# A change to a kernel

A Trainium2 kernel in raw Bass. Each change is traced through the code before it is run; then its result is given, and at the end why.

## The inputs

From the reference program:

~~~python
D_MODEL = 1024
BATCH = 1
SEQ = 512
DEPTH = 1
N_META = 16
ATT_HEADS = 8
ATT_HEAD_DIM = D_MODEL // 16
ATT_WIDTH = ATT_HEADS * ATT_HEAD_DIM
KV_LATENT = D_MODEL // 8
IDX_HEADS = 4
IDX_DIM = D_MODEL // 16
TOPK_MAX = 256
Q_BLOCK = 128
ML_HEADS = 4
ML_V_DIM = D_MODEL // 8
ML_QK_DIM = ML_V_DIM // 2
ML_WIDTH = ML_HEADS * ML_V_DIM
ML_CHUNK = 64
CONV_WIDTH = 4
GATE_SOFTCAP = 15.0
M_INIT = -1e30
D_FF = ((8 * D_MODEL // 3 + 255) // 256) * 256
LN_EPS = 1e-5
IN_SIZES = (ATT_WIDTH, KV_LATENT, IDX_HEADS * IDX_DIM, IDX_DIM, IDX_HEADS,
            2 * ML_HEADS * ML_QK_DIM, ML_WIDTH, ML_WIDTH, ML_HEADS, ML_HEADS)
D_IN = sum(IN_SIZES)
kernel_name = "hymba_dsa_mlstm_macaron_deepnorm"
_drawn_inputs = setup_inputs
def setup_inputs(seed: int = 0) -> dict:
    key = jax.random.key(seed)
    ks = jax.random.split(key, 24)
    beta = (8 * DEPTH) ** -0.25
    f32 = jnp.float32
    def nrm(k, shape, scale):
        return jax.random.normal(k, shape, f32) * scale
    return {
        "x": nrm(ks[0], (BATCH, SEQ, D_MODEL), 1.0),
        "meta_tokens": nrm(ks[1], (N_META, D_MODEL), 1.0),
        "ln1_g": 1.0 + nrm(ks[2], (DEPTH, D_MODEL), 0.02),
        "ln1_b": nrm(ks[3], (DEPTH, D_MODEL), 0.02),
        "ffn1_w_gate": nrm(ks[4], (DEPTH, D_MODEL, D_FF), D_MODEL ** -0.5),
        "ffn1_w_up": nrm(ks[5], (DEPTH, D_MODEL, D_FF), D_MODEL ** -0.5),
        "ffn1_w_down": nrm(ks[6], (DEPTH, D_FF, D_MODEL), D_FF ** -0.5 * beta),
        "w_in": nrm(ks[7], (DEPTH, D_MODEL, D_IN), D_MODEL ** -0.5),
        "w_uk": nrm(ks[8], (DEPTH, ATT_HEADS, ATT_HEAD_DIM, KV_LATENT), ATT_HEAD_DIM ** -0.5),
        "w_uv": nrm(ks[9], (DEPTH, ATT_HEADS, KV_LATENT, ATT_HEAD_DIM), KV_LATENT ** -0.5),
        "kv_norm_g": 1.0 + nrm(ks[10], (DEPTH, KV_LATENT), 0.02),
        "conv_w": nrm(ks[11], (DEPTH, CONV_WIDTH, 2 * ML_HEADS * ML_QK_DIM), CONV_WIDTH ** -0.5),
        "b_igate": nrm(ks[12], (DEPTH, ML_HEADS), 0.1),
        "b_fgate": jnp.linspace(3.0, 6.0, ML_HEADS, dtype=f32)[None, :] + nrm(ks[13], (DEPTH, ML_HEADS), 0.1),
        "ml_norm_g": 1.0 + nrm(ks[14], (DEPTH, ML_WIDTH), 0.02),
        "w_out": nrm(ks[15], (DEPTH, D_MODEL, D_MODEL), D_MODEL ** -0.5 * beta),
        "ln2_g": 1.0 + nrm(ks[16], (DEPTH, D_MODEL), 0.02),
        "ln2_b": nrm(ks[17], (DEPTH, D_MODEL), 0.02),
        "ffn2_w_gate": nrm(ks[18], (DEPTH, D_MODEL, D_FF), D_MODEL ** -0.5),
        "ffn2_w_up": nrm(ks[19], (DEPTH, D_MODEL, D_FF), D_MODEL ** -0.5),
        "ffn2_w_down": nrm(ks[20], (DEPTH, D_FF, D_MODEL), D_FF ** -0.5 * beta),
        "ln3_g": 1.0 + nrm(ks[21], (DEPTH, D_MODEL), 0.02),
        "ln3_b": nrm(ks[22], (DEPTH, D_MODEL), 0.02),
    }
def setup_inputs(seed=0):
    import zlib
    import numpy as np
    out = dict(_drawn_inputs(seed))
    spreads = {}
    factors = {'kv_norm_g': 8.0,
     'b_igate': 64.0,
     'ml_norm_g': 44.838,
     'ln2_g': 2.832,
     'ln2_b': 2.835,
     'ln3_g': 7.568,
     'ln3_b': 7.78}
    for name, (base, spread) in spreads.items():
        noise = np.random.default_rng([zlib.crc32(name.encode()), seed]).standard_normal(out[name].shape)
        drawn = base * np.exp(spread * noise) if base else spread * noise
        out[name] = __import__('jax').numpy.asarray(drawn.astype(out[name].dtype))
    for name, factor in factors.items():
        out[name] = (out[name] * factor).astype(out[name].dtype)
    return out
~~~

## The kernel

This version passes the check below. Parts that the changes do not touch are left out, as marked.

~~~python
from contextlib import ExitStack
import numpy as np
import concourse.bass as bass
from concourse import mybir
F32 = mybir.dt.float32
F32R = mybir.dt.float32r
ALU = mybir.AluOpType
ACT = mybir.ActivationFunctionType
AX = mybir.AxisListType
P = 128
D = 1024
KT = D // P
N_META = 16
SEQ = 512
T = N_META + SEQ
# ... lines 16 to 27 left out
ATT_SCALE = ATT_D ** -0.5
K_SCALE = 64 ** -0.5
START = [0] + [N_META + P * j for j in range(4)]
ROWS = [N_META] + [P] * 4
NT = len(START)
END = [s + r for s, r in zip(START, ROWS)]
# ... lines 34 to 36 left out
UW = 2048
HALF_W = UW // 2
# ... lines 39 to 41 left out
FFN_UNITS = FT + 2 * KT
MIX_UNITS = 14
UNIT0 = {0: 0, 2: FFN_UNITS + MIX_UNITS}
MIX0 = FFN_UNITS
N_PROJ = 10
LATE_UNITS = {1: 12, 3: 13, 5: 14}
GROUPS = 2 * (NT - 1)
VW = ML_DV + 2
V_G = [0, 16]
V_B = [8, 24]
# ... lines 52 to 57 stand in the diff
def build(nc, a, out):
    ctx = ExitStack()
    with ctx:
        def sb(name, shape, dt=F32, scope=ctx):
            return scope.enter_context(nc.sbuf_tensor(name, shape, dt))
        def sem(name):
            return ctx.enter_context(nc.semaphore(name))
        ps = ctx.enter_context(nc.psum_tensor("ps", [P, 8, 512], F32))
# ... lines 66 to 68 left out
        wraw = sb("wraw", [P, 2, UW])
        whi = sb("whi", [P, 2, UW], F32R)
        wlo = sb("wlo", [P, 2, UW], F32R)
        sil = sb("sil", [P, 2, T])
# ... lines 73 to 75 left out
        vec = sb("vec", [P, NV])
# ... lines 77 to 80 left out
        def flat(v, p):
            return v if p == 0 else v[:, N_META:T]
# ... lines 83 to 90 left out
        def part(v, p, e):
            return v[:, e * HT:(e + 1) * HT] if p == 0 else v[:, N_META + e * HALF_SEQ:N_META + (e + 1) * HALF_SEQ]
        def part_bank(b, p, e):
            return ps[:, b + e, 0:(HT, HALF_SEQ)[p]]
        def parts(v, p):
            return halves(v) if p == 0 else halves(v[:, N_META:T])
        def part_banks(b, p):
            return ps[:, b:b + 2, 0:(HT, HALF_SEQ)[p]]
        split_scope = ExitStack()
        xh = sb("xh", [P, KT, T], F32R, split_scope)
        xl = sb("xl", [P, KT, T], F32R, split_scope)
# ... lines 102 to 140 left out
        bst3 = sil[:, 0, 0:4 * KT * 6].rearrange("p (j n) -> p j n", j=4)
        mv3 = sil[:, 0, 192:200].rearrange("p (j n) -> p j n", j=4)
        sd3, rstd3 = sil[:, 0, 200:204], sil[:, 0, 204:208]
# ... lines 144 to 157 left out
        kw = sil[:, :, :].rearrange("p e t -> p (e t)")[:, 0:1024].rearrange("p (i f) -> p i f", i=4)
        e_arg, k_arg = sil[0:4, 0, :], sil[0:4, 1, :]
# ... lines 160 to 183 left out
        gate0_lo = sem("gate0_lo")
        w_hi = sem("w_hi")
        w_lo = sem("w_lo")
        w_used = sem("w_used")
        F = []
        for p in range(3):
            names = ["gate_done", "silu_done", "mul_done", "hh_done", "hl_done"] if p != 1 else []
# ... lines 191 to 197 stand in the diff
        par_in = sem("par_in")
        pad_ready = sem("pad_ready")
        idx_done = sem("idx_done")
        relu_done = sem("relu_done")
        acc_done = sem("acc_done")
        idx_masked = sem("idx_masked")
        keep_ready = sem("keep_ready")
# ... lines 205 to 277 left out
        def filled(eng, use):
            if use % 2 == 0:
                eng.wait_ge(half_done, use // 2 + 1)
            else:
                eng.wait_ge(w_used, MIX0 + use // 2 + 1)
# ... lines 283 to 288 left out
        def slot3(t, s, n):
            return t[:, s, 0:(UW // n if n != P else UW // P) * n].rearrange("p (k n) -> p k n", n=n)
        @block.sync
        def _(sp):
# ... lines 293 to 298 left out
            def slot_free(u, first):
                if not first:
                    sp.wait_ge(w_lo, u - 1)
# ... lines 302 to 340 left out
            def mixer():
                for n in range(MIX_UNITS):
                    u = MIX0 + n
# ... lines 344 to 346 left out
                    if n == 1:
# ... lines 348 to 350 left out
                        continue
                    if n == 3:
                        load_mixer_params()
                    if n < N_PROJ:
                        c0 = {0: C_QI, 2: C_QA, 3: C_QA + 256, 4: C_QK, 5: C_QK + 256, 6: C_V, 7: C_V + 256,
                              8: C_O, 9: C_O + 256}[n]
                        src = w_in[:, :, c0:c0 + 256]
                    else:
                        src = w_out[:, :, (n - N_PROJ) * 256:(n - N_PROJ + 1) * 256]
                    for k0 in (0, 4):
                        sp.dma_start(dst[:, k0:k0 + 4, :], src[:, k0:k0 + 4, :]).then_inc(raw_in[s], 16)
# ... lines 362 to 384 left out
        def _(pool):
# ... lines 386 to 395 left out
            def x_lo(k, hi_sem, n, done, p):
                pool.wait_ge(hi_sem, n)
                pool.tensor_tensor(flat(xl[:, k, :], p), flat(x[:, k, :], p), flat(xh[:, k, :], p).bitcast(F32), ALU.subtract)\
                    .then_inc(done, 1)
            def sums(p):
                s = F[p]
# ... lines 402 to 410 left out
                zs, ss = flat(zsum, p), flat(ssum, p)
                def add(m, sq_slot, n):
                    pool.wait_ge(s["z_done"], n)
                    pool.tensor_tensor(zs, zs, flat(x[:, m, :], p), ALU.add).then_inc(s["zsum_done"], 1)
                    pool.wait_ge(s["sq_done"], n)
                    pool.tensor_tensor(ss, ss, flat(sil[:, sq_slot, :], p), ALU.add).then_inc(s["sums_done"], 1)
                    pool.wait_ge(s["zsum_done"], n)
                    pool.wait_ge(s["sums_done"], n + 2)
                if p != 1:
                    with pool.Fori(0, KT // 2 - 1) as i:
                        for e in range(2):
                            add(2 * i + e, e, 2 * i + (e + 1))
                    add(KT - 2, 0, KT - 1)
                    return
# ... lines 425 to 431 stand in the diff
                pool.wait_ge(w_hi, u + 1)
                pool.tensor_tensor(wlo[:, u % 2, :], wraw[:, u % 2, :], whi[:, u % 2, :].bitcast(F32), ALU.subtract)\
                    .then_inc(w_lo, 1)
            def mixer():
                pool.wait_ge(w_used, FFN_UNITS)
                pool.memset(up[:, :, 0:CONV - 1], 0.0).then_inc(pad_ready, 1)
                link(pool.memset(sel, 0.0))
# ... lines 439 to 441 left out
                link(pool.memset(selp, 0.0))
                pool.affine_select(out=selp.rearrange("p (c e n) -> p c e n", c=2, e=2),
                                   in_=selp.rearrange("p (c e n) -> p c e n", c=2, e=2),
                                   compare_op=ALU.not_equal, fill=1.0, base=0, pattern=[[-2, 2], [-1, 2], [0, 64]],
                                   channel_multiplier=1).then_inc(pad_ready, 1)
                pool.memset(v1[:, :, :, ML_DV:VW], 1.0).then_inc(pad_ready, 1)
                link(pool.memset(keep8[:, :, :], TAKEN))
# ... lines 449 to 458 stand in the diff
                    pool.affine_select(out=d, in_=d, compare_op=ALU.is_ge, fill=-MASKED if j == 1 else MASKED, base=0,
                                       pattern=[[-1, P]], channel_multiplier=1).then_inc(idx_masked, 1)
                def causal_mask(j):
                    pool.wait_ge(bias_ready, j)
                    d = sc[:, SC_OFF[j] + START[j]:SC_OFF[j] + END[j]]
                    pool.affine_select(out=d, in_=d, compare_op=ALU.is_ge, fill=UNPICKED, base=0,
                                       pattern=[[-1, P]], channel_multiplier=1).then_inc(mask_ready, 1)
# ... lines 466 to 470 left out
                pool.wait_ge(w_lo, MIX0 + 6)
                mix_lo(6)
                causal_mask(1)
                mix_lo(7)
# ... lines 475 to 477 left out
                mix_lo(8)
                decay_mask(2)
                decay_mask(3)
                mix_lo(9)
                causal_mask(3)
                mix_lo(N_PROJ)
                causal_mask(NT - 1)
                for h in range(ML_H):
                    pool.wait_ge(yml_hi, h + 1)
                    pool.tensor_tensor(xl[:, 4 + h, N_META:T], yml(h), xh[:, 4 + h, N_META:T].bitcast(F32),
                                       ALU.subtract)\
                        .then_inc(yml_lo, 1)
                mix_lo(N_PROJ + 1)
# ... lines 491 to 498 left out
        def _(act):
# ... lines 500 to 509 left out
            def input_hi():
                for k in range(KT):
# ... lines 512 to 514 left out
                    if k == KT // 2:
                        act.wait_ge(raw_in[0], 32)
                        act.activation(whi[:, 0, HALF_W:UW], wraw[:, 0, HALF_W:UW], ACT.Copy).then_inc(w_hi, 1)
                    if k == KT - 2:
                        hi(1, 1, UW, False, first=True)
                    act.wait_ge(x_copied, k + 1)
                    act.activation(xh[:, k, :], x[:, k, :], ACT.Copy).then_inc(xin_hi, 1)
            def ffn(p):
                s, u0, late = F[p], UNIT0[p], p > 0
                def hidden(f, e, first):
# ... lines 525 to 527 left out
                    act.activation(cols(sil[:, e, :], p), bank(4 * e, p), ACT.Silu).then_inc(s["silu_done"], 1)
                    act.wait_ge(s["mul_done"], f + 1)
                    act.activation(flat(hh[:, f, :], p), flat(ht[:, e, :], p), ACT.Copy).then_inc(s["hh_done"], 1)
                hidden(0, 0, True)
                hi(u0 + 2, 0, UW, late)
                hidden(1, 1, True)
                with act.Fori(1, FT // 2 - 1) as i:
                    for e in range(2):
                        hi(2 * i + (u0 + 1 + e), 1 - e, UW, late)
                        hidden(2 * i + e, e, False)
                hi(u0 + FT - 1, 1, UW, late)
# ... lines 539 to 557 left out
            def last_rows(t):
# ... lines 559 to 562 left out
                act.activation(sd3[:, 2 * t:2 * t + 2], mv3[:, 2 * t:2 * t + 2, 1], ACT.Sqrt).then_inc(sd3_done, 1)
# ... lines 564 to 567 left out
            def square(p, m, e):
                s = F[p]
                act.wait_ge(s["z_done"], m + 1)
                act.wait_ge(s["sums_done"], m + 1)
                act.activation(flat(sil[:, e, :], p), flat(x[:, m, :], p), ACT.Square).then_inc(s["sq_done"], 1)
            def norm(p):
                s = F[p]
                for e in range(2):
                    act.wait_ge(s["z_done"], KT + e)
                    act.wait_ge(s["sums_done"], KT)
                    act.activation(part(sil[:, 1, :], p, e), part(x[:, KT - 1, :], p, e), ACT.Square).then_inc(s["sq_done"], 1)
# ... lines 579 to 585 stand in the diff
                for k in range(KT):
                    act.wait_ge(s["norm_done"], k + 1)
                    if k == 0:
# ... lines 589 to 596 stand in the diff
            def mixer():
                for c in range(2):
                    proj_out(c, ps[:, 2 * c, :], qi[:, c, N_META:T])
# ... lines 600 to 606 stand in the diff
                act.wait_ge(c_ms, 1)
                act.activation(crms[:, 1, :], crms[:, 0, :], ACT.Sqrt).then_inc(c_sd, 1)
                for c in range(2):
                    act.wait_ge(ki_turned, c + 1)
                    r = slice(64 * c, 64 * c + 64)
                    act.activation(kit[r, 0:END[3]], ps[r, 4 + 2 * c, 0:END[3]], ACT.Copy)
                    act.activation(kit[r, END[3]:T], ps[r, 5 + 2 * c, 0:P], ACT.Copy).then_inc(ki_ready, 1)
                proj_out(4, ps[:, 0, :], qa[:, 0, N_META:T])
                for k in range(4 * (NT - 1)):
# ... lines 616 to 619 left out
                    src = keys(ROWS[j], END[j], 4 + 2 * (k % 2))
                    dst = like_keys(sil[0:ROWS[j], k % 2, 0:END[j]], END[j])
                    act.activation(dst, src, ACT.Relu).then_inc(relu_done, 1)
                act.wait_ge(gate_in, 1)
                link(act.activation(gate[:, :, :], gate[:, :, :], ACT.Tanh, scale=1.0 / SOFTCAP))
                link(act.activation(gate2[:, :, :], gate[:, :, 4:8], ACT.Exp, scale=-SOFTCAP))
                act.activation(gate2[:, :, :], gate2[:, :, :], ACT.Ln, bias=1.0).then_inc(gate_act, 1)
# ... lines 627 to 630 left out
                hi(MIX0 + 4, 0, UW, False)
                for c in range(2):
                    proj_out(6 + c, ps[:, 2 * c, :], qa[:, 2 + c, N_META:T])
                hi(MIX0 + 5, 1, UW, True)
                act.wait_ge(pad_ready, 1)
                def qk_out(n):
                    for c in range(2):
                        proj_out(2 * n + c, pair(2 * c), halves(up[:, 2 * (n - 4) + c, CONV - 1:CONV - 1 + T]))
                    hi(MIX0 + n + 2, n % 2, UW, True)
                def v_out(n, part):
                    h0 = 2 * (n - 6)
                    if part == 0:
                        proj_out(2 * n, ps[:, 0:2, :].rearrange("p b (j h v) -> p (b j) h v", j=2, h=2),
                                 v1[:, 0:4, h0:h0 + 2, 0:ML_DV])
                    else:
                        proj_out(2 * n + 1, ps[:, 2, 0:256].rearrange("p (h v) -> p h v", h=2),
                                 v1[:, 4, h0:h0 + 2, 0:ML_DV])
                        hi(MIX0 + n + 2, n % 2, UW, True)
# ... lines 649 to 653 left out
                def decays(h):
                    act.wait_ge(nm_spread, h + 1)
                    for j in range(1, NT):
                        act.activation(wts[:, j - 1, place[h], :], ps[:, 5 + h % 2, (j - 1) * P:j * P], ACT.Relu,
                                       bias=tok[:, j, h:h + 1], scale=-1.0).then_inc(arg_done, 1)
                    act.wait_ge(arg_done, 4 * (h + 1))
                    act.activation(wts[:, :, place[h], :], wts[:, :, place[h], :], ACT.Exp, scale=-1.0).then_inc(exp_done, 1)
# ... lines 661 to 668 left out
                act.activation(tok[:, :, 0:4], tt[:, :, 0:4], ACT.Copy, scale=-1.0).then_inc(tok_ready, 1)
# ... lines 670 to 687 left out
                hi(MIX0 + 10, 0, UW, True)
# ... lines 689 to 699 left out
                for m in range(KT - 1):
                    square(1, m, m % 2)
                    if m in LATE_UNITS:
                        hi(MIX0 + LATE_UNITS[m], LATE_UNITS[m] % 2, UW, True)
            def mlstm_sd():
                act.wait_ge(ml_var, 1)
                act.activation(mls[:, 0, :], mls[:, 0, :], ACT.Sqrt).then_inc(ml_sd, 1)
            def mlstm_hi(h):
                act.wait_ge(yml_ready, h + 1)
                act.activation(xh[:, 4 + h, N_META:T], yml(h), ACT.Copy).then_inc(yml_hi, 1)
            def attention():
                def exps(G, qs):
                    j, g = 1 + G // 2, G % 2
                    n = END[j]
                    for q in qs:
# ... lines 715 to 721 left out
                        act.activation(pbuf[G % 2][:, q, 0:n], sil[:, k % 2, 0:n], ACT.Exp,
                                       bias=nmax[:, j, h:h + 1], scale=ATT_SCALE,
# ... lines 724 to 734 left out
                for G in range(GROUPS + 1):
                    for half in range(2):
# ... lines 737 to 744 left out
                        if (G, half) == (2, 1):
                            hi(MIX0 + 11, 1, UW, True)
# ... lines 747 to 759 left out
            def att_hi(j):
                act.wait_ge(yt_turned, j)
                act.activation(xh[:, 0:4, START[j]:END[j]], ps[:, 2, :].rearrange("p (c r) -> p c r", c=4),
# ... lines 763 to 772 left out
        def _(pe):
            def split_product(s, col, k, b, first, last, data, p=0, passes=(0, 1, 2)):
                w_h, w_l = whi[:, s, col:col + P], wlo[:, s, col:col + P]
                a_h, a_l = data
                for n, (w, v) in enumerate(((w_h, a_h), (w_l, a_h), (w_h, a_l))):
                    if n in passes:
# ... lines 779 to 781 left out
            X = (xh, xl)
# ... lines 783 to 787 left out
                    pe.wait_ge(rows_in[k // 4], 16 * 2)
                for j in range(NT):
                    dst = ps[:, b, START[j]:END[j]] if j < 4 else ps[:, b + 1, 0:P]
                    tp = pe.transpose(dst, xin[0:ROWS[j], j, k * P:(k + 1) * P], ident[0:ROWS[j], 0:ROWS[j]])
                tp.then_inc(x_turned, 1)
            def ffn(p):
                s, u0 = F[p], UNIT0[p]
                x_hi, x_ready = (xin_hi, x_split) if p == 0 else (F[1]["hi_done"], F[1]["split_done"])
# ... lines 796 to 802 stand in the diff
                                    mm.then_inc(w_used if m else s["gate_done"], 1)
                if p == 0:
                    pe.wait_ge(const_ready, 2)
                    keep_warm(WARM_START)
                    for k in range(4):
                        turn(k)
                    pe.wait_ge(gate0_lo, 1)
                    first_unit(range(4), (0,))
                    pe.wait_ge(w_lo, 1)
# ... lines 812 to 821 left out
                else:
                    pe.wait_ge(w_lo, u0 + 1)
                    first_unit(range(KT), (0, 1))
                def gate_up(f, u, e):
                    pe.wait_ge(w_lo, u + 1)
# ... lines 827 to 836 left out
                def down(m, b, u):
                    for half in range(2):
                        pe.wait_ge(w_lo, u + (half + 1))
# ... lines 840 to 872 left out
            def first_down_by_tokens(u):
                for e, half, k0, k1 in ((0, 0, 0, HALF_FT), (1, 0, 0, 4), (0, 1, 0, HALF_FT), (1, 0, 4, HALF_FT),
                                        (1, 1, 0, HALF_FT)):
                    pe.wait_ge(w_lo, u + (half + 1))
                    for k in range(k0, k1):
                        kk = half * HALF_FT + k
                        w_h, w_l = whi[:, half, k * P:(k + 1) * P], wlo[:, half, k * P:(k + 1) * P]
                        a_h, a_l = part(hh[:, kk, :], 0, e), part(hl[:, kk, :], 0, e)
                        dst = part_bank(2, 0, e)
# ... lines 882 to 886 left out
                    if (e, half) == (0, 1):
                        mm.then_inc(F[0]["part_done"], 1)
                    elif e == 1 and k1 == HALF_FT:
                        mm.then_inc(w_used, 1)
            def last_out_by_tokens():
                s = (MIX0 + MIX_UNITS - 1) % 2
                for e in range(2):
                    tokens = slice(N_META + e * HALF_SEQ, N_META + (e + 1) * HALF_SEQ)
                    for k in range(KT):
                        w_h, w_l = whi[:, s, k * 256 + P:(k + 1) * 256], wlo[:, s, k * 256 + P:(k + 1) * 256]
                        dst = part_bank(0, 1, e)
                        pe.matmul(dst, w_h, xh[:, k, tokens], start=(k == 0), stop=False)
                        pe.matmul(dst, w_l, xh[:, k, tokens], start=False, stop=False)
                        mm = pe.matmul(dst, w_h, xl[:, k, tokens], start=False, stop=(k == KT - 1))
                        if (e, k) == (1, 4):
                            stats(1, 0)
                    mm.then_inc(w_used if e else F[1]["part_done"], 1)
            def down_by_tokens(u, turn_z):
                s = F[2]
# ... lines 906 to 911 left out
                for t in range(2):
                    t0 = N_META + t * HALF_SEQ
                    for half in range(2):
                        pe.wait_ge(w_lo, u + (half + 1))
# ... lines 916 to 934 left out
            def stats(p, e):
                s = F[p]
# ... lines 937 to 939 left out
                for b, v in ((4, zsum), (6, ssum)):
                    pe.matmul(part_bank(b, p, e), mean_w[:, :], part(v, p, e), start=True, stop=False)
                    done, last = ("z_done", x[:, KT - 1, :]) if b == 4 else ("sq_done", sil[:, 1, :])
                    pe.wait_ge(s[done], KT + e)
                    pe.matmul(part_bank(b, p, e), mean_w[:, :], part(last, p, e), start=False, stop=True)\
                        .then_inc(s["stats_done"], 1)
            def by_feature(n, use, mc, p=0):
                u = MIX0 + n
# ... lines 948 to 950 left out
            def by_token(dst, j, w_h, w_l):
                for k in range(KT):
                    t0 = START[j]
                    v_h, v_l = xh[:, k, t0:t0 + P], xl[:, k, t0:t0 + P]
                    for n, (v, w) in enumerate(((v_h, w_h(k)), (v_l, w_h(k)), (v_h, w_l(k)))):
                        mm = pe.matmul(dst, v, w, start=(k == 0 and n == 0), stop=(k == KT - 1 and n == 2))
                return mm
            def bank_pair_free(use):
                if use >= 2:
                    pe.wait_ge(proj_evac, use - 1)
            def unit(n, p=0):
                pe.wait_ge(w_lo, MIX0 + n + 1)
# ... lines 963 to 976 stand in the diff
            def mixer():
                s = MIX0 % 2
# ... lines 979 to 990 stand in the diff
                for k in range(4):
                    q_a0(k)
                pe.wait_ge(proj_evac, 4)
                for c in range(2):
                    for j in range(NT):
                        b, o = (4 + 2 * c, START[j]) if j < 4 else (5 + 2 * c, 0)
                        c0 = S_KI - 64 * c
# ... lines 998 to 1004 left out
                for k in range(4 * (NT - 1)):
# ... lines 1006 to 1015 left out
                    if k % 2 == 1:
                        kk = k // 2
                        mm = split_product((MIX0 + 2) % 2, kk * 256 + P, kk, 2, kk == 0, kk == KT - 1, X, 1)
                mm.then_inc(w_used, 1)
                pe.wait_ge(w_lo, MIX0 + 4)
# ... lines 1021 to 1029 left out
                def turn_rows(src, b):
                    for j in range(NT):
                        dst = ps[0:4, b, START[j]:END[j]] if j < 4 else ps[0:4, b + 1, 0:P]
                        mm = pe.transpose(dst, src[0:ROWS[j], j, 0:4], ident[0:ROWS[j], 0:ROWS[j]])
# ... lines 1034 to 1041 left out
                for j in range(NT):
                    for c, src in ((0, ig_row), (4, b_row), (8, k_arg)):
                        mm = pe.transpose(ps[:, 6, 12 * j + c:12 * j + c + 4], src[:, START[j]:START[j] + P], ident[0:4, 0:4])
# ... lines 1045 to 1053 left out
                unit_v(6)
# ... lines 1055 to 1057 left out
                unit_v(7)
# ... lines 1059 to 1075 left out
                for n in range(N_PROJ, MIX_UNITS):
                    for c in range(2):
                        if (n, c) == (MIX_UNITS - 1, 1):
                            last_out_by_tokens()
                            continue
# ... lines 1081 to 1086 left out
            def out_product(n, c, ks, first):
                m = 2 * (n - N_PROJ) + c
                s = (MIX0 + n) % 2
                if first:
                    pe.wait_ge(w_lo, MIX0 + n + 1)
                    if m >= 4:
                        pe.wait_ge(F[1]["z_done"], m - 3)
# ... lines 1094 to 1097 left out
            def o_half(use, k0=0, k1=KT):
                n, c = 8 + (use - 16) // 2, use % 2
                if k0 == 0:
                    pe.wait_ge(w_lo, MIX0 + n + 1)
                    bank_pair_free(use)
                for k in range(k0, k1):
                    mm = split_product((MIX0 + n) % 2, k * 256 + c * P, k, 2 * c, k == 0, k == KT - 1, X, 1)
# ... lines 1105 to 1263 left out
        def _(dve):
# ... lines 1265 to 1269 left out
            def lo(u, s, width):
                dve.wait_ge(w_hi, u + 1)
                dve.tensor_tensor(wlo[:, s, 0:width], wraw[:, s, 0:width], whi[:, s, 0:width].bitcast(F32), ALU.subtract)\
                    .then_inc(w_lo, 1)
            def inputs():
                for k in range(KT):
                    b = 4 + 2 * (k % 2)
                    if k in (3, 4):
                        w = slice(0, HALF_W) if k == 3 else slice(HALF_W, UW)
                        dve.wait_ge(gate0_hi if k == 3 else w_hi, 1)
                        dve.tensor_tensor(wlo[:, 0, w], wraw[:, 0, w], whi[:, 0, w].bitcast(F32), ALU.subtract)\
                            .then_inc(gate0_lo if k == 3 else w_lo, 1)
# ... lines 1282 to 1284 left out
            def residual(p, m, b, c):
# ... lines 1286 to 1292 left out
                dve.scalar_tensor_tensor(ht[:, b // 2, N_META:T] if p == 2 else z, bank(b, p), c, z, ALU.mult, ALU.add)\
                    .then_inc(F[p]["z_done"], 1)
            def ffn(p):
                s, u0 = F[p], UNIT0[p]
                def hidden(f, e):
                    dve.wait_ge(w_used, f + (u0 + 1))
                    dve.wait_ge(s["silu_done"], f + 1)
                    dve.tensor_tensor(cols(ht[:, e, :], p), bank(4 * e + 2, p), cols(sil[:, e, :], p), ALU.mult)\
                        .then_inc(s["mul_done"], 1)
                    dve.wait_ge(s["hh_done"], f + 1)
                    dve.tensor_tensor(flat(hl[:, f, :], p), flat(ht[:, e, :], p), flat(hh[:, f, :], p).bitcast(F32), ALU.subtract)\
                        .then_inc(s["hl_done"], 1)
                if p == 0:
                    lo(u0 + 1, 1, UW)
                hidden(0, 0)
                lo(u0 + 2, 0, UW)
                hidden(1, 1)
                with dve.Fori(1, FT // 2 - 1) as i:
                    for e in range(2):
                        lo(2 * i + (u0 + 1 + e), 1 - e, UW)
                        hidden(2 * i + e, e)
                lo(u0 + FT - 1, 1, UW)
                hidden(FT - 2, 0)
                lo(u0 + FT, 0, DOWN_W)
                hidden(FT - 1, 1)
                lo(u0 + FT + 1, 1, DOWN_W)
                lo(u0 + FT + 2, 0, DOWN_W)
                for m in range(2):
# ... lines 1321 to 1323 left out
                    lo(2 * m + (u0 + FT + 3), 1, DOWN_W)
                    lo(2 * m + (u0 + FT + 4), 0, DOWN_W)
                if p == 0:
                    dve.wait_ge(vec_turned, 1)
                    dve.tensor_copy(vec[:, :], ps[:, 7, 0:NV]).then_inc(vec_ready, 1)
                with dve.Fori(1, KT // 2 - 1) as i:
                    for e in range(2):
# ... lines 1331 to 1334 left out
                        lo(2 * m + (u0 + FT + 3), 1, DOWN_W)
                        lo(2 * m + (u0 + FT + 4), 0, DOWN_W)
# ... lines 1337 to 1339 left out
                lo(u0 + FT + 15, 1, DOWN_W)
# ... lines 1341 to 1346 left out
            def norm_rows():
                def last_residual(t):
                    if t == 0:
                        dve.wait_ge(F[2]["gate_done"], FT + 1)
# ... lines 1351 to 1354 left out
                    dve.scalar_tensor_tensor(ht[:, 1, w], ps[:, 2 + t, 0:HALF_SEQ], 0.5 / ALPHA, x[:, KT - 1, w],
                                             ALU.mult, ALU.add).then_inc(F[2]["z_done"], 1)
                def variance(t):
# ... lines 1358 to 1365 left out
                    dve.tensor_scalar(v, v, EPS / ALPHA ** 2, None, ALU.add).then_inc(var3_done, 1)
# ... lines 1367 to 1369 left out
                def centre(q):
                    v = half_row(zrow, q)
                    dve.scalar_tensor_tensor(v, v, mv3[:, q // 2, 0:1], gb[:, 0, (q % 2) * 512:(q % 2 + 1) * 512],
                                             ALU.subtract, ALU.mult).then_inc(centred, 1)
                def finish(q):
                    dve.wait_ge(centred, q + 1)
                    v = half_row(zrow, q)
                    dve.scalar_tensor_tensor(v, v, rstd3[:, q // 2:q // 2 + 1], gb[:, 1, (q % 2) * 512:(q % 2 + 1) * 512],
                                             ALU.mult, ALU.add).then_inc(out_dve, 1)
# ... lines 1379 to 1398 left out
            def norm(p):
                s = F[p]
                eps = EPS / ALPHA ** 2
                n_sub = [0]
                def last_residual(e):
                    if e == 0:
                        dve.wait_ge(s["part_done"], 1)
                    else:
                        dve.wait_ge(w_used, MIX0 if p == 0 else MIX0 + MIX_UNITS)
                    z = part(x[:, KT - 1, :], p, e)
# ... lines 1409 to 1418 stand in the diff
                    dve.wait_ge(s["sd_done"], e + 1)
                    dve.reciprocal(part_bank(6, p, e), part(sil[:, 1, :], p, e)).then_inc(s["rstd_done"], 1)
                def centre(z, mean):
                    dve.tensor_tensor(z, z, mean, ALU.subtract).then_inc(s["sub_done"], 1)
                    n_sub[0] += 1
                def scale(z, rstd):
                    dve.wait_ge(s["sub_done"], n_sub[0])
                    return dve.tensor_tensor(z, z, rstd, ALU.mult)
                def half_centres(e):
                    for k in range(early):
                        centre(part(x[:, k, :], p, e), part_bank(4, p, e))
                def half_scales(e):
                    dve.wait_ge(s["rstd_done"], e + 1)
                    for k in range(early):
                        ins = scale(part(x[:, k, :], p, e), part_bank(6, p, e))
                        if e == 1:
                            ins.then_inc(s["norm_done"], 1)
                early = 3 if p == 0 else 1
                last_residual(0)
                variance(0)
                half_centres(0)
                if p == 1:
                    last_residual(1)
                inverse(0)
# ... lines 1443 to 1449 stand in the diff
                half_scales(1)
                centre(parts(x[:, early, :], p), part_banks(4, p))
                for k in range(early, KT):
                    n = n_sub[0]
                    if k + 1 < KT:
# ... lines 1455 to 1461 stand in the diff
                dve.wait_ge(par_in, 16 * 5)
                dve.tensor_tensor(gate[:, :, :], cs[:, :, S_IF:S_IF + 8], bg[:, :].unsqueeze(1).broadcast_to([P, NT, 8]), ALU.add)\
                    .then_inc(gate_in, 1)
                sq = qk_flat[:, 0:NT * LAT].rearrange("p (j c) -> p j c", j=NT)
# ... lines 1466 to 1471 stand in the diff
                link(dve.tensor_tensor(cmat, cmat, crms[:, 0, :].unsqueeze(2).broadcast_to([P, NT, LAT]), ALU.mult))
                dve.tensor_tensor(cmat, cmat, kvg[:, :].unsqueeze(1).broadcast_to([P, NT, LAT]), ALU.mult).then_inc(c_ready, 1)
                for k in range(4 * (NT - 1)):
                    j, h = 1 + k // 4, k % 4
                    dst = sc[:, SC_OFF[j]:SC_OFF[j] + END[j]]
                    dve.wait_ge(relu_done, k + 1)
                    src = sil[:, k % 2, 0:END[j]]
                    if h == 0:
                        dve.tensor_scalar(dst, src, wi[:, j, 0:1], None, ALU.mult).then_inc(acc_done, 1)
                    else:
                        dve.wait_ge(acc_done, k)
                        dve.scalar_tensor_tensor(dst, src, wi[:, j, h:h + 1], dst, ALU.mult, ALU.add).then_inc(acc_done, 1)
            def drop_lowest():
                w = sc[:, SC_OFF[1]:SC_OFF[1] + END[1]]
                back = sil[:, 0, 0:END[1]]
                dve.wait_ge(idx_masked, 1)
                dve.wait_ge(keep_ready, 1)
                link(dve.tensor_scalar(back, w[:, ::-1], -1.0, None, ALU.mult))
# ... lines 1490 to 1493 left out
                dve.tensor_scalar(w, back[:, ::-1], (MASKED + TAKEN) / 2, UNPICKED, ALU.is_lt, ALU.mult).then_inc(bias_ready, 1)
            def select(j, r0=0, r1=TOPK // 8):
# ... lines 1496 to 1500 left out
                if r1 == TOPK // 8:
                    dve.tensor_scalar(w, w, (MASKED + TAKEN) / 2, UNPICKED, ALU.is_gt, ALU.mult).then_inc(bias_ready, 1)
            def gate_rows():
                link(dve.memset(m_row, 0.0))
                def fetch(row, b, c):
                    dve.tensor_scalar(row[:, 0:END[3]], ps[0:4, b, 0:END[3]], c, None, ALU.mult)
                    return dve.tensor_scalar(row[:, END[3]:T], ps[0:4, b + 1, 0:P], c, None, ALU.mult)
# ... lines 1508 to 1511 left out
                dve.wait_ge(w_lo, MIX0 + 4)
                lo(MIX0 + 4, 0, UW)
                link(dve.tensor_tensor_scan(b_row, lf_row, m_row, 0.0, ALU.add, ALU.add))
                link(dve.tensor_tensor(ig_row, ig_row, b_row, ALU.subtract))
                link(dve.tensor_tensor_scan(m_row, ig_row, ig_row, -1.0e30, ALU.max, ALU.max))
                link(dve.tensor_scalar(lf_row, m_row, -1.0, None, ALU.mult))
                for j in range(1, NT):
                    dve.tensor_scalar(e_arg[:, START[j]:END[j]], lf_row[:, START[j]:END[j]], m_row[:, START[j] - 1:START[j]],
                                      None, ALU.add)
                for j in range(NT):
                    dve.tensor_scalar(k_arg[:, START[j]:END[j]], ig_row[:, START[j]:END[j]], lf_row[:, END[j] - 1:END[j]],
                                      None, ALU.add)
                dve.scalar_tensor_tensor(b_row, b_row, -1.0, m_row, ALU.mult, ALU.subtract).then_inc(row_ready, 1)
            def convolve(tiles):
                for c in tiles:
                    dve.wait_ge(proj_evac, 8 + c + 1)
                    for t in range(CONV):
                        tap = vec[:, V_CONV + 4 * t + c:V_CONV + 4 * t + c + 1]
                        src = up[:, c, t:t + T]
                        if t == 0:
                            ins = dve.tensor_scalar(qk[:, c, :], src, tap, None, ALU.mult)
                        else:
                            ins = dve.scalar_tensor_tensor(qk[:, c, :], src, tap, qk[:, c, :], ALU.mult, ALU.add)
# ... lines 1535 to 1537 left out
            def decayed_queries():
                dve.wait_ge(esp_ready, 2)
                for c in range(2):
                    dve.wait_ge(qk_ready, c + 1)
                    dve.tensor_tensor(qs[:, c, :], qk[:, c, N_META:T], esp[:, c, :], ALU.mult).then_inc(qs_ready, 1)
            def decayed_keys():
                for i in range(4):
# ... lines 1545 to 1547 left out
                    dve.scalar_tensor_tensor(kw[0:R, i, :].rearrange("p (h d) -> p h d", h=ML_H),
                                             kt.rearrange("p (h d) -> p h d", h=ML_H), K_SCALE,
                                             tok[0:R, i, 8:12].unsqueeze(2).broadcast_to([R, ML_H, 64]),
                                             ALU.mult, ALU.mult).then_inc(kw_ready, 1)
            def states():
# ... lines 1553 to 1555 left out
                for j in range(1, 4):
                    for c in range(2):
                        b, o = (4 + 3 * c, j * VW) if j < 3 else (3, c * VW)
                        e = END[j] - 1 - N_META
                        ins = dve.scalar_tensor_tensor(st[:, j, c, :], st[:, j - 1, c, :], esp[:, c, e:e + 1],
                                                       ps[:, b, o:o + VW], ALU.mult, ALU.add)
# ... lines 1562 to 1564 left out
            def mlstm():
                def weights(j):
# ... lines 1567 to 1570 left out
                    dve.scalar_tensor_tensor(d, ps[:, 5:7, 0:2 * P], K_SCALE, d, ALU.mult, ALU.mult).then_inc(wt_ready, 1)
# ... lines 1572 to 1575 left out
            def mlstm_norm():
# ... lines 1577 to 1589 left out
                link(dve.scalar_tensor_tensor(hj(mls[:, 0, :]), den, -1.0, den, ALU.mult, ALU.max))
                link(dve.tensor_tensor(hj(mls[:, 0, :]), hj(mls[:, 0, :]), em, ALU.max))
                link(dve.reciprocal(mls[:, 1, :], mls[:, 0, :]))
                link(dve.tensor_tensor(mls[:, 0, :], mls[:, 1, :], mls[:, 1, :], ALU.mult))
                link(dve.tensor_tensor(mls[:, 0, :], mls[:, 0, :], mv[:, :, 1], ALU.mult))
                dve.tensor_scalar(mls[:, 0, :], mls[:, 0, :], EPS, None, ALU.add).then_inc(ml_var, 1)
                dve.wait_ge(ml_sd, 1)
                link(dve.reciprocal(mls[:, 2, :], mls[:, 0, :]))
                link(dve.tensor_tensor(mls[:, 2, :], mls[:, 2, :], mls[:, 1, :], ALU.mult))
            def normed_mlstm(heads):
                for h in heads:
                    for j in range(4):
                        q = h * 4 + j
                        v = nums[:, h, j, 0:ML_DV]
                        ins = dve.tensor_scalar(v, v, mv[:, q, 0:1], mls[:, 2, q:q + 1], ALU.subtract, ALU.mult)
                    ins.then_inc(hn_ready, 1)
            def gated_mlstm(heads):
                for h in heads:
                    dve.wait_ge(hn_turned, h + 1)
                    g = vec[:, V_MLG + h:V_MLG + h + 1]
                    dve.scalar_tensor_tensor(yml(h), ps[:, h, :], g, sg[:, h, N_META:T], ALU.mult, ALU.mult)\
                        .then_inc(yml_ready, 1)
            def attention():
                def masked(k):
# ... lines 1614 to 1620 left out
                    dst, msk = (like_keys(v, n) for v in (sil[:, k % 2, 0:n], sc[:, SC_OFF[j]:SC_OFF[j] + n]))
                    dve.tensor_tensor_reduce(dst, keys(P, n, 4 + 2 * (k % 2)), msk, 1.0, -3.0e38, ALU.add, ALU.max,
                                             smax[:, j, h:h + 1]).then_inc(s_masked, 1)
                    dve.wait_ge(s_masked, k + 1)
                    dve.tensor_scalar(nmax[:, j, h:h + 1], smax[:, j, h:h + 1], -ATT_SCALE, None, ALU.mult)\
                        .then_inc(nmax_ready, 1)
                def normalise(j):
# ... lines 1628 to 1632 left out
                    dve.tensor_tensor(yatt.rearrange("p (h d) -> p h d", h=ATT_H),
                                      ps[:, 2, :].rearrange("p (h d) -> p h d", h=ATT_H),
                                      rinv[:, j, :].unsqueeze(2).broadcast_to([P, ATT_H, ATT_D]), ALU.mult).then_inc(y_ready, 1)
                def att_lo(j):
                    dve.wait_ge(ya_hi, j)
                    dve.tensor_tensor(xl[:, 0:4, START[j]:END[j]], ps[:, 2, :].rearrange("p (c r) -> p c r", c=4),
                                      xh[:, 0:4, START[j]:END[j]].bitcast(F32), ALU.subtract).then_inc(ya_lo, 1)
# ... lines 1640 to 1663 left out
                                copy_even(G - 1, (0, 1))
                    if G >= 1:
                        copy_even(G - 1, range(2, last_tile + 1))
                        if late is not None:
                            att_lo(late)
                        late = last_tile if (G - 1) % 2 else None
                normalise(late)
                att_lo(late)
# ... lines 1672 to 1677 stand in the diff
            gate_rows()
            lo(MIX0 + 5, 1, UW)
            select(2)
            convolve((0, 1))
            select(3, 0, 6)
            convolve((2, 3))
            decayed_queries()
# ... lines 1685 to 1690 left out
            for m in range(KT - 1):
                residual(1, m, 4 + m % 4, 1.0 / ALPHA)
                if m in LATE_UNITS:
                    lo(MIX0 + LATE_UNITS[m], LATE_UNITS[m] % 2, UW)
            norm(1)
            lo(UNIT0[2] + 1, 1, UW)
# ... lines 1697 to 1714 left out
~~~

## The check

Each version is built for the chip and then run in the instruction-level simulator with its race detector on. The run must end, and the outputs must be finite and agree with the reference within bounds. A version can fail by a data race, a semaphore race, a deadlock, NaN or inf, wrong values, a read of memory that it has not written, or a refusal by the build. The simulator fills memory that was never written with NaN and refuses most reads of bytes that still belong to an earlier tile.

## Change 1, to the kernel above

~~~diff
--- before.py
+++ after.py
@@ -52,6 +52,7 @@
 V_MLG, V_CONV = 32, 36
 NV = V_CONV + CONV * 4
 WARM_START, WARM_NORM = 10, 32
+OWN_LO = 2
 MASKED, TAKEN, UNPICKED = -2.0e38, -3.0e38, -1.0e30
 ABSENT = 3.2e38
 DROPS = END[1] - TOPK
@@ -191,7 +192,7 @@
             names += ["z_done"]
             if p != 2:
                 names += ["sq_done", "sums_done", "zsum_done", "stats_done", "mu2_done", "var_done", "varc_done",
-                          "sd_done", "rstd_done", "sub_done", "norm_done", "hi_done", "aff_done", "split_done", "part_done"]
+                          "sd_done", "rstd_done", "sub_done", "norm_done", "hi_done", "aff_done", "split_done", "part_done", "own_done"]
             F.append({n: sem(f"{n}{p}") for n in names})
         half_done = sem("half_done")
         proj_evac = sem("proj_evac")
@@ -425,7 +426,7 @@
                 for m in range(KT - 1):
                     add(m, m % 2, m + 1)
             def norm_lo(p):
-                for k in range(KT):
+                for k in range(KT - OWN_LO):
                     x_lo(k, F[p]["aff_done"], k + 1, F[p]["split_done"], p)
             def mix_lo(n):
                 u = MIX0 + n
@@ -449,10 +450,11 @@
                 pool.affine_select(out=keep8[:, :, :], in_=keep8[:, :, :], compare_op=ALU.is_ge, fill=ABSENT,
                                    base=DROPS - P, pattern=[[-8, 2], [-1, 8]], channel_multiplier=1)\
                     .then_inc(keep_ready, 1)
+                pool.wait_ge(w_lo, MIX0)
+                mix_lo(0)
                 norm_lo(0)
                 pool.wait_ge(w_lo, MIX0 + 2)
                 mix_lo(2)
-                mix_lo(3)
                 for j in range(1, NT):
                     pool.wait_ge(acc_done, 4 * j)
                     d = sc[:, SC_OFF[j] + START[j]:SC_OFF[j] + END[j]]
@@ -579,7 +581,7 @@
                     act.wait_ge(s["stats_done"], 2 * e + 1)
                     act.activation(part(sil[:, 0, :], p, e), part_bank(4, p, e), ACT.Square).then_inc(s["mu2_done"], 1)
                     act.wait_ge(s["varc_done"], e + 1)
-                    act.activation(part(sil[:, 1, :], p, e), part(sil[:, 0, :], p, e), ACT.Sqrt).then_inc(s["sd_done"], 1)
+                    act.activation(part(sil[:, 1, :], p, e), part_bank(6, p, e), ACT.Sqrt).then_inc(s["sd_done"], 1)
                     if p == 0 and e == 0:
                         hi(MIX0, 0, UW, False)
                 hi(MIX0 + 1 if p == 0 else UNIT0[2] + 1, 1, UW, True)
@@ -589,8 +591,15 @@
                         act.wait_ge(vec_ready, 1)
                     g, b = vec[:, V_G[p] + k:V_G[p] + k + 1], vec[:, V_B[p] + k:V_B[p] + k + 1]
                     xk = flat(x[:, k, :], p)
-                    act.activation(flat(xh[:, k, :], p), xk, ACT.Identity, bias=b, scale=g).then_inc(s["hi_done"], 1)
-                    act.activation(xk, xk, ACT.Identity, bias=b, scale=g).then_inc(s["aff_done"], 1)
+                    if k < KT - OWN_LO:
+                        act.activation(flat(xh[:, k, :], p), xk, ACT.Identity, bias=b, scale=g).then_inc(s["hi_done"], 1)
+                        act.activation(xk, xk, ACT.Identity, bias=b, scale=g).then_inc(s["aff_done"], 1)
+                    else:
+                        act.activation(flat(xh[:, k, :], p), xk, ACT.Identity, bias=b).then_inc(s["hi_done"], 1)
+                for k in range(KT - OWN_LO, KT):
+                    act.wait_ge(s["own_done"], k - (KT - OWN_LO) + 1)
+                    xk = flat(x[:, k, :], p)
+                    act.activation(xk, xk, ACT.Identity, bias=vec[:, V_B[p] + k:V_B[p] + k + 1]).then_inc(s["aff_done"], 1)
             def proj_out(n, src, dst, func=ACT.Copy):
                 filled(act, n)
                 act.activation(dst, src, func).then_inc(proj_evac, 1)
@@ -600,7 +609,7 @@
                 hi(MIX0 + 2, 0, UW, False)
                 for n, (j0, j1) in ((2, (0, 4)), (3, (4, 5))):
                     filled(act, n)
-                    src = ps[:, 0:2, :] if n == 2 else ps[:, 2, 0:256]
+                    src = ps[:, 4:6, :] if n == 2 else ps[:, 6, 0:256]
                     dst = cs[:, j0:j1, :].rearrange("p j n -> p (j n)")
                     act.activation(halves(dst) if n == 2 else dst, src, ACT.Copy).then_inc(proj_evac, 1)
                 hi(MIX0 + 3, 1, UW, True)
@@ -796,7 +805,10 @@
                 def first_unit(ks, ms):
                     for k in ks:
                         for passes, done in (((0, 1), x_hi), ((2,), x_ready)):
-                            pe.wait_ge(done, k + 1)
+                            if p == 2 and passes == (2,) and k >= KT - OWN_LO:
+                                pe.wait_ge(F[1]["own_done"], k - (KT - OWN_LO) + 1)
+                            else:
+                                pe.wait_ge(done, k + 1)
                             for m in ms:
                                 mm = split_product(0, m * KT * P + k * P, k, 2 * m, k == 0, k == KT - 1, X, p, passes)
                                 if k == KT - 1 and passes == (2,):
@@ -963,14 +975,14 @@
                 for c in range(2):
                     bank_pair_free(2 * n + c)
                     by_feature(n, 2 * n + c, c, p)
-            def unit_v(n):
+            def unit_v(n, b0=0):
                 u = MIX0 + n
                 s = u % 2
                 pe.wait_ge(w_lo, u + 1)
                 for j in range(NT):
-                    if j in (0, 4):
+                    if b0 == 0 and j in (0, 4):
                         bank_pair_free(2 * n + j // 4)
-                    mm = by_token(ps[:, j // 2, (j % 2) * 256:(j % 2) * 256 + 256], j,
+                    mm = by_token(ps[:, b0 + j // 2, (j % 2) * 256:(j % 2) * 256 + 256], j,
                                   lambda k: whi[:, s, k * 256:(k + 1) * 256], lambda k: wlo[:, s, k * 256:(k + 1) * 256])
                     if j >= 3:
                         mm.then_inc(half_done if j == 3 else w_used, 1)
@@ -979,12 +991,15 @@
                 pe.wait_ge(w_lo, MIX0 + 1)
                 for k in range(KT):
                     for passes, done in (((0, 1), "hi_done"), ((2,), "split_done")):
-                        pe.wait_ge(F[0][done], k + 1)
+                        if passes == (2,) and k >= KT - OWN_LO:
+                            pe.wait_ge(F[0]["own_done"], k - (KT - OWN_LO) + 1)
+                        else:
+                            pe.wait_ge(F[0][done], k + 1)
                         for c in range(2):
                             mm = split_product(s, k * 256 + c * P, k, 2 * c, k == 0, k == KT - 1, X, 1, passes)
                             if k == KT - 1 and passes == (2,):
                                 mm.then_inc(w_used if c else half_done, 1)
-                unit_v(1)
+                unit_v(1, 4)
                 pe.wait_ge(w_lo, MIX0 + 3)
                 bank_pair_free(4)
                 q_a0 = lambda k: split_product((MIX0 + 2) % 2, k * 256, k, 0, k == 0, k == KT - 1, X, 1)
@@ -1409,10 +1424,10 @@
                     dve.scalar_tensor_tensor(z, part_bank(2 if p == 0 else 0, p, e), 0.5 / ALPHA if p == 0 else 1.0 / ALPHA, z,
                                              ALU.mult, ALU.add).then_inc(s["z_done"], 1)
                 def variance(e):
-                    var = part(sil[:, 0, :], p, e)
+                    var = part_bank(6, p, e)
                     dve.wait_ge(s["stats_done"], 2 * e + 2)
                     dve.wait_ge(s["mu2_done"], e + 1)
-                    dve.tensor_tensor(var, part_bank(6, p, e), var, ALU.subtract).then_inc(s["var_done"], 1)
+                    dve.tensor_tensor(var, var, part(sil[:, 0, :], p, e), ALU.subtract).then_inc(s["var_done"], 1)
                     dve.wait_ge(s["var_done"], e + 1)
                     dve.tensor_scalar(var, var, eps, eps, ALU.add, ALU.max).then_inc(s["varc_done"], 1)
                 def inverse(e):
@@ -1443,7 +1458,6 @@
                 half_scales(0)
                 if p == 0:
                     last_residual(1)
-                    lo(MIX0, 0, UW)
                 variance(1)
                 half_centres(1)
                 inverse(1)
@@ -1455,7 +1469,16 @@
                         centre(parts(x[:, k + 1, :], p), part_banks(4, p))
                     dve.wait_ge(s["sub_done"], n)
                     z = parts(x[:, k, :], p)
-                    dve.tensor_tensor(z, z, part_banks(6, p), ALU.mult).then_inc(s["norm_done"], 1)
+                    if k < KT - OWN_LO:
+                        dve.tensor_tensor(z, z, part_banks(6, p), ALU.mult).then_inc(s["norm_done"], 1)
+                        continue
+                    g = vec[:, V_G[p] + k:V_G[p] + k + 1]
+                    dve.scalar_tensor_tensor(z, z, g, part_banks(6, p), ALU.mult, ALU.mult).then_inc(s["norm_done"], 1)
+                for q in range(KT - OWN_LO, KT):
+                    b = vec[:, V_B[p] + q:V_B[p] + q + 1]
+                    dve.wait_ge(s["hi_done"], q + 1)
+                    dve.scalar_tensor_tensor(flat(xl[:, q, :], p), flat(x[:, q, :], p), b,
+                                             flat(xh[:, q, :], p).bitcast(F32), ALU.add, ALU.subtract)                        .then_inc(s["own_done"], 1)
             def index_scores():
                 dve.wait_ge(proj_evac, 4)
                 link(dve.tensor_scalar(wi[:, :, :], cs[:, :, S_WI:S_WI + 4], IDX_SCALE, None, ALU.mult))
@@ -1466,6 +1489,8 @@
                 link(dve.tensor_tensor(sq, cmat, cmat, ALU.mult))
                 link(dve.tensor_reduce(crms[:, 0, :], sq, AX.X, ALU.add))
                 dve.tensor_scalar(crms[:, 0, :], crms[:, 0, :], 1.0 / LAT, EPS, ALU.mult, ALU.add).then_inc(c_ms, 1)
+                dve.wait_ge(w_lo, MIX0 + 3)
+                lo(MIX0 + 3, 1, UW)
                 dve.wait_ge(c_sd, 1)
                 dve.wait_ge(ki_turned, 2)
                 link(dve.reciprocal(crms[:, 0, :], crms[:, 1, :]))
@@ -1672,6 +1697,7 @@
             inputs()
             ffn(0)
             norm(0)
+            dve.wait_ge(w_lo, MIX0 + 1)
             lo(MIX0 + 1, 1, UW)
             index_scores()
             drop_lowest()
~~~

### Trace

1. The diff, hunk by hunk.
 - `OWN_LO = 2` is new; semaphores `own_done0` and `own_done1` are new.
 - `norm_lo` covers k=0..5 only.
 - Pool `mixer` gains `wait_ge(w_lo, MIX0)` and `mix_lo(0)`, and loses `mix_lo(3)`.
 - `Sqrt` reads PSUM banks 6+e instead of `sil[:,0]`.
 - ScalarE treats k=6,7 apart: bias only, with x updated in a later loop that waits on `own_done`.
 - The unit 1 evacuation reads banks 4, 5, 6 instead of 0, 1, 2.
 - PE `first_unit` and `mixer` wait `own_done` for k=6,7; `unit_v(1, 4)` drops its bank waits.
 - DVE variance lives in bank 6+e; `lo(MIX0)` goes; k=6,7 scale by g and DVE writes their `xl`.
 - DVE gains `lo(MIX0 + 3)` and two `w_lo` waits.

2. Arithmetic for k=6,7. DVE leaves x = (z·g)·rstd. ScalarE writes `xh` = x + b, rounded. DVE writes `xl` = (x + b) − `xh`. ScalarE then sets x = x + b. For k<6, g·x + b is as before. The values agree up to rounding. Operands: the scaling takes z from SBUF, g as a [P,1] scalar and rstd from PSUM, so only one tensor input is in PSUM, within the limit the Trainium skill gives on its PSUM page.

3. Could x or `xh` be read too early by DVE, or overwritten under it? For q=6 DVE waits `hi_done` 7, and ScalarE got there after `norm_done` 7. The in-place x write waits `own_done` 1 for k=6 and 2 for k=7. `own_done` is incremented in order by one engine. ScalarE issues both `hi_done` increments before its first `own_done` wait, so there is no cycle. DVE reads and ScalarE writes are ordered.

4. Does DVE overwrite `xl` that PE still reads? For p=0 the last readers were gate/up units, and DVE has waited `w_used` MIX0. For p=1 `last_residual(1)` waits `w_used` MIX0+MIX_UNITS, after all output products. It is closed for both.

5. Who writes `vec` before DVE reads g? DVE itself, by `tensor_copy(vec...)` in `ffn(0)`, with many DVE operations and self-waits such as `var_done` between. The Trainium skill warns about a same-engine read directly after the write; one intervening operation is said to remove it, and a strict-FIFO queue with `var_done` counted later carries the order. The same covers b.

6. `split_done` now reaches 6, not 8. Printed waiters: PE `mixer` and `first_unit` at p=2. Both switch at k>=6 to `own_done` 1 and 2. At p=0 `first_unit` uses `x_split`, untouched. Unprinted waiters cannot be judged.

7. Transitivity: formerly `split_done` 8 implied `aff_done` 8, so later x readers might have leaned on it. Now PE may start before ScalarE has added b to x[:,6] and x[:,7]. The next x readers are DVE residuals. For p=1 those follow `silu_done` and `hh_done` waits in `hidden`, increments that ScalarE makes after its own loop. For p=0 they follow `proj_evac` waits from ScalarE's mixer, also after that loop. ScalarE's FIFO closes it.

8. `w_lo` order with two writers. After the FFN, DVE has reached FT+16 = FFN_UNITS = MIX0. Pool waits MIX0, then makes MIX0+1. DVE waits MIX0+1, then `lo(MIX0+1)` makes MIX0+2. Pool waits MIX0+2, `mix_lo(2)` makes MIX0+3. DVE waits MIX0+3, `lo(MIX0+3)` makes MIX0+4. Later `wait_ge(w_lo, MIX0 + 4)` passes. Pool's next is gated at MIX0+6. Each hand-over is waited, so no two increments compete.

9. Deadlock around that chain? `mix_lo(0)` needs `w_hi` MIX0+1, from `hi(MIX0, 0)` after the e=0 `Sqrt`, which needs nothing from it. PE's first product needs `w_lo` MIX0+1, `split_done` from Pool's `norm_lo(0)` straight after, and `own_done` from DVE. `unit_v(1, 4)` waits MIX0+2. `mix_lo(2)` needs `hi(MIX0+2)`, after ScalarE's two evacuations. `lo(MIX0+3)` needs `hi(MIX0+3, 1, ...)`, which precedes ScalarE's `c_ms` wait. DVE issues `c_ms` before it waits. PE's key transposes need `proj_evac` 4 and MIX0+3, not MIX0+4. There is no cycle.

10. Buffer slots: `mix_lo(0)` writes `wlo[:, 0]` after Pool's `w_used` FFN_UNITS wait, so the old weights are read out. `lo(MIX0+3)` writes slot 1 after `proj_evac` 4, and `filled(act, 3)` means `w_used` MIX0+2, so unit 1 is finished. SP's `slot_free` follows `w_lo`, whose values keep their meaning.

11. Variance in PSUM: DVE reads bank 6+e after `stats_done` 2e+2 and writes it in place; ScalarE's `Sqrt` waits `varc_done` e+1; DVE's reciprocal into that bank waits `sd_done` e+1. Meanwhile DVE touches bank 4 (centres) and the residual bank; for e=0 PE's second stats are in banks 5 and 7. Bank 6 with e=0 and bank 7 with e=1 never have two engines at once. The warm-up matmuls' bank is in unprinted lines. The subtraction order, E[z²] − mu², is kept, and 4-byte PSUM writes are allowed.

12. `unit_v(1, 4)`: j=0..4 go to banks 4,4,5,5,6. Do DVE norm reads of banks 4 to 7 still run? PE has just waited `own_done` 2, which follows every centre and scale in DVE order. ScalarE's PSUM reads for statistics are older. ScalarE's evacuation reads `ps[:, 4:6, :]` after `half_done` 2 and `ps[:, 6, 0:256]` after `w_used` MIX0+2. These match.

13. Do the dropped `bank_pair_free` waits matter? Banks 0 and 2 hold unit 0 while ScalarE evacuates. `q_a0` writes bank 0 after `bank_pair_free(4)`, that is `proj_evac` 3, past use 0. Transposes enter banks 4 to 7 after `proj_evac` 4, past uses 2 and 3. The later product into bank 2 is past use 1. At p=2, `first_unit` uses banks 0 and 2; the next gate/up in banks 4 and 6 follows `own_done` 2.

14. Forecast: no fault found. The riskiest new access is `unit_v(1, 4)` writing banks 4 to 6 with no bank wait of its own; the preceding `own_done` 2 wait closes it. The remaining doubt is unprinted waits on `split_done` and the warm-up bank. A pass is expected.

Verdict before the run: it passes the check (chance of passing: 87 in 100).

### Result

The version passed the check.

## Why change 1 passed

A near version failed with a semaphore race:

~~~text
SemaphoreRace: DVE (I-5418) increments semaphore 116:w_lo from 39 to 40 and is not ordered after SP (I-143)'s wait for it >= 39, which can be met by Pool (I-374) (incremented it to 39) and also by this update: on hardware the wait may pass after either.
~~~

From that version to this one:

~~~diff
--- before.py
+++ after.py
@@ -451,4 +451,5 @@
                                    base=DROPS - P, pattern=[[-8, 2], [-1, 8]], channel_multiplier=1)\
                     .then_inc(keep_ready, 1)
+                pool.wait_ge(w_lo, MIX0)
                 mix_lo(0)
                 norm_lo(0)
@@ -1697,4 +1698,5 @@
             ffn(0)
             norm(0)
+            dve.wait_ge(w_lo, MIX0 + 1)
             lo(MIX0 + 1, 1, UW)
             index_scores()
~~~

`w_lo` is one counter that both Pool and DVE increment, before the change as after it. FT is 22, so MIX0 is 38. Pool's `mix_lo(0)` takes it from 38 to 39, and DVE's `lo(MIX0 + 1, 1, UW)` takes it from 39 to 40. Before the change DVE made both increments, in its own order.

SP's `slot_free` waits `sp.wait_ge(w_lo, u - 1)`; 39 is the value for unit 40, which is MIX0 + 2. That wait must mean that unit MIX0 is split.

The near version lacked `dve.wait_ge(w_lo, MIX0 + 1)`. `lo` itself waits only for `w_hi`, so DVE's increment could come before Pool's. The message says so: DVE's step from 39 to 40 "is not ordered after SP (I-143)'s wait for it >= 39", which Pool's or DVE's update can meet. Had DVE's come first, SP could refill `wraw` slot 0 under Pool's subtraction, and PE's `pe.wait_ge(w_lo, MIX0 + 1)` could pass before `wlo` slot 0 was written; that outcome was not run.

With the wait, DVE adds only after Pool's 39, so Pool alone meets that threshold. The rule behind the message: an increment that a wait did not count and that could also meet it must be ordered after that wait or after the increments that the wait counted. The next two hand-overs have waits too: Pool at MIX0 + 2, DVE at MIX0 + 3.

The trace in hindsight. Step 8 decided it: it runs `w_lo` from MIX0 to MIX0+4 and finds a wait at each change of writer, the DVE wait at MIX0+1 included. It did not name SP's wait for 39, the one the near version's message concerns; step 10 touches `slot_free` only briefly.

Recounted: FT + 16 is 38, `filled(act, 3)` is `w_used` MIX0+2, and `unit_v(1, 4)` uses banks 4, 4, 5, 5, 6.

Steps 6 and 11 left open unprinted `split_done` waiters and the warm-up bank. The pass shows no fault there in the simulator; it settles nothing about the chip.

To carry over. When one step of a counted semaphore moves to another engine, check that the next increment, on the old engine, is ordered after the moved one or after every wait for the moved one's value, and list every engine that waits for that value.
